# A change to a kernel

A Trainium2 kernel in raw Bass. Each change is traced through the code before it is run; then its result is given, and at the end why.

## The inputs

From the reference program:

~~~python
D_MODEL = 1024
BATCH = 1
SEQ = 1024
DEPTH = 1
DEC_BATCH = 8
DEC_SEQ = 1
PAST_LEN = 2048
PAGE_SIZE = 128
H_A = 4
HD_A = 64
G_B = 4
CHUNK_B = 128
W_B = 256
H_C = 4
HD_C = 64
DILATED_PAIRS = ((128, 1), (512, 4), (2048, 16))
WINDOW_C = 2048
N_BUCKETS = 32
MAX_DIST = 2048
POOL_WINDOWS = (2, 4, 8, 16)
G_D = 4
C_D = 64
POOL_BUF = 15
N_BRANCH = 4
MIX_W = 256
Q_BLOCK = 128
D_IN = 3 * H_A * HD_A + H_A + 2 * W_B + 3 * H_C * HD_C + G_D * C_D
N_EXPERTS = 16
N_GROUPS = 4
TOP_K = 2
D_EXPERT = 256
ALPHA = (2 * DEPTH) ** 0.25
BETA = (8 * DEPTH) ** -0.25
LN_EPS = 1e-5
NEG_INF = -1e30
kernel_name = 'hybrid_fox_gmlp_dilated_pool_moe_step'
~~~

The reference program's inputs, by name, type and shape:

~~~text
x_prompt: float32 [1, 1024, 1024]
x_sample: float32 [8, 1, 1024]
cache_k_a: float32 [1, 160, 128, 4, 64]
cache_v_a: float32 [1, 160, 128, 4, 64]
cache_logf_a: float32 [1, 160, 128, 4]
state_k_c: float32 [1, 8, 2048, 4, 64]
state_v_c: float32 [1, 8, 2048, 4, 64]
state_pool_d: float32 [1, 8, 15, 256]
page_table: int32 [8, 16]
w_in: float32 [1, 1024, 2308]
b_forget: float32 [1, 4]
sgu_ln_g: float32 [1, 256]
sgu_ln_b: float32 [1, 256]
w_spatial: float32 [1, 4, 128, 128]
b_spatial: float32 [1, 4, 128]
t5_table: float32 [32, 4]
w_pool: float32 [1, 4, 64, 64]
pool_scale: float32 [1, 256]
w_gate: float32 [1, 1024, 4096]
b_gate: float32 [1, 4, 1024]
w_branch: float32 [1, 4, 256, 1024]
w_out: float32 [1, 1024, 1024]
ln1_g: float32 [1, 1024]
ln1_b: float32 [1, 1024]
w_router: float32 [1024, 16]
b_router: float32 [16]
w1: float32 [1, 16, 1024, 256]
w3: float32 [1, 16, 1024, 256]
w2: float32 [1, 16, 256, 1024]
ln2_g: float32 [1, 1024]
ln2_b: float32 [1, 1024]
~~~

## The kernel

This version passes the check below. Parts that the changes do not touch are left out, as marked.

~~~python
import math
from contextlib import ExitStack
import numpy as np
import concourse.bass as bass
from concourse import mybir
F32 = mybir.dt.float32
F32R = mybir.dt.float32r
I32 = mybir.dt.int32
U32 = mybir.dt.uint32
ALU = mybir.AluOpType
ACT = mybir.ActivationFunctionType
AX = mybir.AxisListType
P = 128
D = 1024
KD = D // P
# ... lines 16 to 18 left out
TOK = SEQ + NB
# ... lines 20 to 42 left out
RORDER = (8, 0, 1, 2, 3, 4, 5, 6, 7)
# ... lines 44 to 47 left out
def rows(t):
    return P if t < NT else NB
def build(nc, a):
    ctx = ExitStack()
    with ctx:
# ... lines 53 to 66 left out
        def S(name):
            name = GOES_ON.get(name, (name, 0))[0]
            if name not in sems:
                sems[name] = ctx.enter_context(nc.semaphore(name))
            return sems[name]
# ... lines 72 to 74 left out
        XT, OT, MT, RING = 0, TOKB, 2 * TOKB, 3 * TOKB
        RINGB = TOKB + 8192
        QK = RING + RINGB
# ... lines 78 to 83 left out
        mT = at(MT, [P, KD, TOK])
# ... lines 85 to 165 left out
        ps = ctx.enter_context(nc.psum_tensor("ps", [P, 8, 512], F32))
# ... lines 167 to 190 left out
        WORDER = RORDER
# ... lines 192 to 196 left out
        mL = at(MT, [P, KD, TOK], F32R)
        mring = at(QK + 16384, [P, 3, KD, P], F32R)
# ... lines 199 to 227 left out
        for nm, shape, dt in (("before", [P, P], F32), ("ones2", [P, P], F32), ("valid", [P, 9], F32), ("tileno", [P, OVER], F32),
                              ("brow", [P, 16], F32), ("first", [P, 16], F32), ("base", [P, 16], F32), ("token", [P, 9], F32)):
# ... lines 230 to 265 left out
        def emit_sp2(sp):
# ... lines 267 to 281 left out
            for nm in ("before", "valid", "tileno", "first", "base", "token"):
                sp.dma_start(rt[nm][:], a[nm]).then_inc(S("rc"), 16)
            sp.dma_start(rt["brow"][:], a["b_router"].to_broadcast([P, NE])).then_inc(S("rc"), 16)
            def load_x(s):
                t = WORDER[s]
                r = rows(t)
# ... lines 288 to 321 left out
            def store_x1(s):
                t = WORDER[s]
                r = rows(t)
# ... lines 325 to 335 left out
            load_w13(2, a["w13"][1])
            load_w13(3, a["w13"][1])
            sp.wait_ge(S("z"), NT + 1)
            load_w2(0, a["w2"][0])
            load_w2(2, a["w2"][2])
            for s in range(NT - 2, NT + 1):
                store_x1(s)
            sp.wait_ge(S("mask"), len(BATCHES))
            sp.wait_ge(S("lg"), NT + 1)
            sp.wait_ge(S("scat"), 16 * 2 * (NT + 1))
            load_rows(0)
            load_rows(1)
            sp.wait_ge(S("w13l"), N("w13l", 1))
            load_w13(4, a["w13"][2])
            sp.wait_ge(S("routed"), 1)
            load_w2(1, a["w2"][1])
            load_rows(2)
            sp.wait_ge(S("w13l"), N("w13l", 2))
            load_w13(5, a["w13"][2])
            for q in range(NQ):
                if q + 3 < NQ:
                    load_rows(q + 3)
                    src13, src2 = expert(q + 3)
                    for m in (2 * q + 6, 2 * q + 7):
                        sp.wait_ge(S("w13l"), N("w13l", m - 3))
                        load_w13(m, src13)
                if q + 3 < NQ:
                    sp.wait_ge(S("down"), N("down", q + 1))
                    load_w2(q + 3, src2)
            sp.wait_ge(S("w13l"), N("w13l", 2 * NQ))
            sp.wait_ge(S("hid"), N("hid", 2 * NQ))
            sp.dma_start(ln2[:, 0, :], a["ln2_g"].to_broadcast([P, D])).then_inc(S("ln2"), 16)
            sp.dma_start(ln2[:, 1, :], a["ln2_b"].to_broadcast([P, D])).then_inc(S("ln2"), 16)
            for u in range(2):
                sp.wait_ge(S(f"ys{u}"), 16 * (NQ // 2))
            for s in range(NT + 1):
                t = WORDER[s]
                r = rows(t)
                sp.dma_start(acc[0:r, s, 0:D], a["yd"][t * P:t * P + r, :]).then_inc(S(f"yg{s}"), 16)
            for s in range(NT + 1):
                t = WORDER[s]
                sp.wait_ge(S("y_ready"), s + 1)
                dst = a["y_p"][t * P:(t + 1) * P, :] if t < NT else a["y_s"]
                sp.dma_start(dst, acc[0:rows(t), s, 0:D]).then_inc(S("out"), 16)
            sp.wait_ge(S("out"), 16 * (5 + NT + 1))
            for nm in ("st0", "st1"):
                sp.wait_ge(S(nm), 16 * NT)
            for nm in ("out_pool", "out_vc", "out_va", "out_vb"):
                sp.wait_ge(S(nm), 16)
            sp.wait_ge(S("out_lf"), 32)
        def emit_pe2(pe, mm, tr):
            def mm3(out, hi, lo, mhi, mlo, start, stop):
                mm(out, hi, mhi, start=start, stop=False)
                mm(out, hi, mlo, start=False, stop=False)
                return mm(out, lo, mhi, start=False, stop=stop)
            for n in range(4):
                if n:
                    pe.wait_ge(S("os"), N("os", n))
                else:
                    pe.wait_ge(S("x2"), N("x2", 2 * KD))
                with pe.Fori(0, KD // 2) as i:
                    for u in range(2):
                        pe.wait_ge(S("wsplit"), i * 4 + (16 * n + 2 * u + 2))
                        hi, lo = wH[u], wL[:, u, :]
                        for c in range(3):
                            s = ((u + c) % 2) * 2
                            tk = slice(c * CH, (c + 1) * CH)
                            pe.wait_ge(S("mp"), i * 6 + (24 * n + 3 * u + c + 1))
                            for k in range(KD):
                                w = slice(k * P, (k + 1) * P)
                                m = mm3(ps[:, s, 0:CH], hi[:, w], lo[:, w], xH[:, k, tk], xL[:, k, tk], k == 0, k == KD - 1)
                            m.then_inc(S("mg"), 1)
                            if n == 0:
                                pe.wait_ge(S("so"), 3)
                            for f in range(2):
                                w = slice(D + f * P, D + (f + 1) * P)
                                m = mm3(ps[:, s + 1, 0:CH], hi[:, w], lo[:, w], oH[:, n, f, tk], oL[:, n, f, tk], f == 0, f == 1)
                            m.then_inc(S("mb"), 1)
            def y_half(s, n):
                t = WORDER[s]
# ... lines 416 to 425 stand in the diff
                            wo_hi[n][:, k, :], wo_lo[n][:, k, :], k == 0, k == KD - 1)
                if n == 1:
                    m.then_inc(S("y1"), 1)
            def batch_of(s):
                return sum(s >= b1 for _, b1 in BATCHES)
            def x1_transposes(s):
                r = rows(WORDER[s])
                pe.wait_ge(S("x1"), s + 1)
                if s == 0:
                    pe.wait_ge(S("wo"), 48)
                else:
                    pe.wait_ge(S("x1T"), s)
                for k in range(KD):
                    m = tr(ps[:, 4 + k // 4, (k % 4) * P:(k % 4) * P + r], acc[0:r, s, k * P:(k + 1) * P], r)
                m.then_inc(S("x1tr"), 1)
            def logits(s):
                r = rows(WORDER[s])
                pe.wait_ge(S("x1T"), s + 1)
                if s == BATCHES[2][0]:
                    pe.wait_ge(S("near"), 1)
                for k in range(KD):
                    m = mm(ps[0:r, 6 + batch_of(s) % 2, s * NE:(s + 1) * NE], x1T[:, k, 0:r], wr[:, k, :],
                           start=(k == 0), stop=(k == KD - 1))
                m.then_inc(S("lg"), 1)
            def positions(b):
                s0, s1 = BATCHES[b]
                pe.wait_ge(S("mask"), b + 1)
                m_ = rt["chosen"][:, s0:s1, :].rearrange("p t e -> p (t e)")
                w = NE * (s1 - s0)
                mm(ps[:, 6 + b % 2, 256:256 + w], rt["before"][:], m_, start=True, stop=True)
                mm(ps[:, 6 + b % 2, 384:384 + w], rt["ones2"][:], m_, start=True, stop=True).then_inc(S("pos"), 1)
            y_half(0, 0)
            y_half(1, 0)
            y_half(0, 1)
            y_half(1, 1)
            for s in range(2, NT + 1):
                y_half(s, 0)
                if s == 2:
                    x1_transposes(0)
                else:
                    logits(s - 2)
                if s == 7:
                    pe.wait_ge(S("rc"), 112)
                    positions(0)
                y_half(s, 1)
                if s == 2:
                    logits(0)
                x1_transposes(s - 1)
            logits(NT - 1)
            positions(1)
            x1_transposes(NT)
            logits(NT)
            positions(2)
            def x_transposes(q):
                u = q % 2
                pe.wait_ge(S(f"xg{u}"), 16 * (q // 2 + 1))
                for half in range(2):
                    if q >= 1:
                        pe.wait_ge(S("xl"), N("xl", 2 * (q - 1) + half + 1))
                    for k in range(4):
                        m = tr(ps[:, 4 + half, k * P:(k + 1) * P], xg[:, u, (4 * half + k) * P:(4 * half + k + 1) * P])
                    m.then_inc(S("xtr"), 1)
            def hidden(q):
                u = q % 2
                if q >= 2:
                    pe.wait_ge(S("h"), N("h", q - 1))
                for half in range(2):
                    j = (2 * q + half) % 3
                    pe.wait_ge(S("xl"), N("xl", 2 * q + half + 1))
                    pe.wait_ge(S("w13l"), N("w13l", 2 * q + half + 1))
                    for k in range(4):
                        m = mm3(ps[:, u, :], xT_hi[u][:, 4 * half + k, :], xT_lo[u][:, 4 * half + k, :],
                                w13_hi[j][:, k, :], w13_lo[j][:, k, :], half + k == 0, half == 1 and k == 3)
                    m.then_inc(S("hid"), 1)
            def h_transposes(q):
                pe.wait_ge(S("h"), N("h", q + 1))
                if q >= 2:
                    pe.wait_ge(S("hT"), N("hT", q - 1))
                for f in range(2):
                    m = tr(ps[:, 6 + q % 2, f * P:(f + 1) * P], hn[:, q % 2, f * P:(f + 1) * P])
                m.then_inc(S("htr"), 1)
            def down(q):
                u = q % 2
                pe.wait_ge(S("hT"), N("hT", q + 1))
                pe.wait_ge(S(f"w2_{q % 3}"), 16 * (q // 3 + 1))
                for c in range(2):
                    if q >= 1:
                        name = "ya" if c == 0 else "yb"
                        pe.wait_ge(S(name), N(name, q))
                    for f in range(2):
                        m = mm(ps[:, 2 + c, :], hT[:, u, f, :], w2[q % 3][:, f, c * 512:(c + 1) * 512], start=(f == 0), stop=(f == 1))
                    m.then_inc(S("dna" if c == 0 else "down"), 1)
            x_transposes(0)
            x_transposes(1)
            hidden(0)
            h_transposes(0)
            for q in range(NQ):
                if q + 1 < NQ:
                    hidden(q + 1)
                if q + 2 < NQ:
                    x_transposes(q + 2)
                down(q)
                if q + 1 < NQ:
                    h_transposes(q + 1)
        def emit_act2(act):
            act.wait_ge(S("zeroed"), 1)
            xs0 = a["xs"].rearrange("(g n p) (c d) -> g c p n d", p=P, n=2, c=2)
            z0 = zeros[:].rearrange("p (o d) -> p o d", o=1).to_broadcast([P, 2, DX // 2])
            for n in range(4):
                with act.Fori(0, KD // 2) as i:
                    for c in range(2):
                        act.dma_start(xs0[bass.ds(i + 4 * n, 1), c].rearrange("g p n d -> (g p) n d"), z0).then_inc(S("xs0"), 16)
                    for j in range(6):
                        bias = wg[:, j // 3, WM:WM + 1]
                        act.wait_ge(S("mp"), i * 6 + (24 * n + j + 1))
                        act.wait_ge(S("mg"), i * 6 + (24 * n + j + 1))
                        act.activation(sg[:, j % 2, :], ps[:, (j % 2) * 2, 0:CH], ACT.Sigmoid, bias=bias
                                       ).then_inc(S("sgd"), 1)
            def merged_high(s):
                t = WORDER[s]
                r = rows(t)
                if s >= 3:
# ... lines 548 to 554 stand in the diff
                act.copy(wo_hi[1][:, k, :], wo_raw[1][:, k, :]).then_inc(S("wo1h"), 1)
            merged_high(2)
            def evict_x1T(s):
                r = rows(WORDER[s])
                act.wait_ge(S("x1tr"), s + 1)
                if s:
                    act.wait_ge(S("lg"), s)
                act.copy(x1T[:, :, 0:r], ps[:, 4:6, :].rearrange("p a b -> p (a b)").rearrange("p (k r) -> p k r", r=P)[:, :, 0:r]
                         ).then_inc(S("x1T"), 1)
            def scores(b):
                s0, s1 = BATCHES[b]
                act.wait_ge(S("lg"), s1)
                act.wait_ge(S("zeroed"), 2)
                for s in range(s0, s1):
                    r = rows(WORDER[s])
                    if r < P:
                        act.activation(rt["s"][0:r, s, :], ps[0:r, 6 + b % 2, s * NE:(s + 1) * NE], ACT.Sigmoid)
                        s0 = s + 1
                act.activation(rt["s"][:, s0:s1, :].rearrange("p t e -> p (t e)"), ps[:, 6 + b % 2, s0 * NE:s1 * NE], ACT.Sigmoid
                               ).then_inc(S("score"), 1)
            for s in range(NT + 1):
                if s == 2:
                    evict_x1T(0)
                if s >= 2:
                    evict_x1T(s - 1)
                act.wait_ge(S("var"), s + 2)
                act.activation(rv[:, 1:2], rv[:, 0:1], ACT.Sqrt).then_inc(S("sd"), 1)
                if s + 3 <= NT:
                    merged_high(s + 3)
                if s == 5:
                    scores(0)
                if s == 7:
                    scores(1)
            def w13_high(m):
                if m >= 3:
                    act.wait_ge(S("hid"), N("hid", m - 2))
                act.wait_ge(S(f"w13_{m % 4}"), 16 * (m // 4 + 1))
                act.copy(w13_hi[m % 3][:].rearrange("p k n -> p (k n)"), w13_raw[m % 4][:].rearrange("p k n -> p (k n)")
                         ).then_inc(S("w13h"), 1)
            def rows_high(q):
                u = q % 2
                if q >= 2:
                    act.wait_ge(S("hid"), N("hid", 2 * (q - 1)))
                for half in range(2):
                    act.wait_ge(S("xtr"), N("xtr", 2 * q + half + 1))
                    act.copy(xT_hi[u][:, 4 * half:4 * half + 4, :].rearrange("p k r -> p (k r)"), ps[:, 4 + half, :]
                             ).then_inc(S("xh"), 1)
            def silu(q):
                act.wait_ge(S("hid"), N("hid", 2 * (q + 1)))
                if q >= 2:
                    act.wait_ge(S("h"), N("h", q - 1))
                act.activation(hs[:, q % 2, :], ps[:, q % 2, 0:FE], ACT.Silu).then_inc(S("hs"), 1)
            def h_evict(q):
                act.wait_ge(S("htr"), N("htr", q + 1))
                if q >= 2:
                    act.wait_ge(S("down"), N("down", q - 1))
                act.copy(hT[:, q % 2].rearrange("p f r -> p (f r)"), ps[:, 6 + q % 2, 0:2 * P]).then_inc(S("hT"), 1)
            def out_low(q):
                u = q % 2
                act.wait_ge(S("dna"), N("dna", q + 1))
                act.wait_ge(S("xl"), N("xl", 2 * (q + 1)))
                if q >= 2:
                    act.wait_ge(S(f"ys{u}"), 16 * (q // 2))
                act.activation(yo[:, u, 0:512], ps[:, 2, :], ACT.Copy, scale=gt[:, q % 4, 1:2]).then_inc(S("ya"), 1)
            w13_high(0)
            w13_high(1)
            evict_x1T(NT)
            scores(2)
            w13_high(2)
            rows_high(0)
            rows_high(1)
            w13_high(3)
            silu(0)
            h_evict(0)
            for q in range(NQ):
                if q + 2 < NQ:
                    w13_high(2 * q + 4)
                if q + 1 < NQ:
                    silu(q + 1)
                if q + 2 < NQ:
                    rows_high(q + 2)
                    w13_high(2 * q + 5)
                out_low(q)
                if q + 1 < NQ:
                    h_evict(q + 1)
            for s in range(NT + 1):
                r = rows(WORDER[s])
                z = acc[0:r, s, 0:D]
                f = fs[0:r, s % 4]
                if s >= 4:
                    act.wait_ge(S("y_ready"), s - 3)
                act.wait_ge(S(f"yg{s}"), 16)
                act.activation(junk[0:r, :], z, ACT.Identity, accum_out=f[:, 0:1]).then_inc(S("sums"), 1)
                act.wait_ge(S("sums"), 3 * s + 1)
                act.activation(f[:, 1:2], f[:, 0:1], ACT.Copy, scale=-1.0 / D).then_inc(S("sums"), 1)
                act.wait_ge(S("sums"), 3 * s + 2)
                act.activation(junk[0:r, :], z, ACT.Square, bias=f[:, 1:2], accum_out=f[:, 2:3]).then_inc(S("sums"), 1)
                act.wait_ge(S("sums"), 3 * s + 3)
                act.activation(f[:, 3:4], f[:, 2:3], ACT.Sqrt, scale=1.0 / D, bias=epsb[0:r, :]).then_inc(S("sd"), 1)
        def emit_dve2(dve, link, last_norm):
            dve.sem_inc(S("mp"), 2)
            def split_weights(g, wait, high_done):
                dve.wait_ge(S(f"wg{g}"), wait)
                dve.tensor_copy(wH[g][:], wg[:, g, 0:WM]).then_inc(S("wsplit"), 1)
                dve.wait_ge(S("wsplit"), high_done)
                dve.tensor_tensor(wL[:, g, 0:WM], wg[:, g, 0:WM], wH[g][:].bitcast(F32), ALU.subtract
                                  ).then_inc(S("wsplit"), 1)
            def split_out_weights(k, done):
                raw, hi, lo = (w[:, bass.ds(k, 1), :].rearrange("p a n -> p (a n)") for w in (wo_raw[0], wo_hi[0], wo_lo[0]))
                dve.wait_ge(S("wo0"), 32)
                dve.tensor_copy(hi, raw).then_inc(S("wo0h"), 1)
                dve.wait_ge(S("wo0h"), done)
                dve.tensor_tensor(lo, raw, hi.bitcast(F32), ALU.subtract).then_inc(S("wo0s"), 1)
            def merge_weight(i, n, u, last):
                ch = i * 2 + u
                for c in range(3):
                    dst = mT[:, bass.ds(ch, 1), c * CH:(c + 1) * CH].rearrange("p a n -> p (a n)")
                    dve.wait_ge(S("sgd"), i * 6 + (24 * n + 3 * u + c + 1))
                    dve.wait_ge(S("mb"), i * 6 + (24 * n + 3 * u + c + 1))
                    g = sg[:, (u + c) % 2, :]
                    bp = ps[:, ((u + c) % 2) * 2 + 1, 0:CH]
                    if n == 0:
                        dve.tensor_tensor(dst, g, bp, ALU.mult).then_inc(S("mp"), 1)
                    else:
                        dve.tensor_tensor(prod[:], g, bp, ALU.mult).then_inc(S("mp"), 1)
                        dve.wait_ge(S("mp"), i * 6 + (24 * n + 3 * u + c + 3))
                        dve.tensor_tensor(dst, dst, prod[:], ALU.add).then_inc(S("macc"), 1)
                        dve.wait_ge(S("macc"), i * 6 + (24 * (n - 1) + 3 * u + c + 1))
                    if c == 1 and not last:
                        split_weights(1 - u, i * 16 + 16 * (4 * n + u + 1), i * 4 + (16 * n + 2 * u + 3))
                dve.sem_inc(S("merge_free"), 1)
            split_weights(0, 16, 1)
            last_norm()
            dve.wait_ge(S("out_vc"), 16)
            def split_out(n):
                link(dve.tensor_copy(oH[:, n], oT[:, n]))
                return dve.tensor_tensor(oL[:, n], oT[:, n], oH[:, n].bitcast(F32), ALU.subtract)
            split_out(0).then_inc(S("so"), 1)
            dve.wait_ge(S("oD"), 1)
            for n in range(4):
                if n < 3:
                    split_out(n + 1).then_inc(S("os"), 1)
                with dve.Fori(0, KD // 2 - (n == 3)) as i:
                    for u in range(2):
# ... lines 699 to 715 stand in the diff
            dve.memset(epsb[:], EPS / ALPHA ** 2)
            dve.wait_ge(S("rc"), 112)
            dve.tensor_copy(acc[:, :, D + 3], rt["token"][:])
            dve.memset(rt["pre"][:, 0, :], 0.0)
            link(dve.memset(rt["s"][:], 0.0))
            dve.sem_inc(S("zeroed"), 1)
            for k in range(KD):
                dve.wait_ge(S("wo1h"), k + 1)
                dve.tensor_tensor(wo_lo[1][:, k, :], wo_raw[1][:, k, :], wo_hi[1][:, k, :].bitcast(F32), ALU.subtract
                                  ).then_inc(S("wo1s"), 1)
            merged_low(2)
            R = rt
            def normed(s):
                r = rows(WORDER[s])
                dve.wait_ge(S(f"xin{s % 2}"), 16 * (s // 2 + 1))
                dve.wait_ge(S("y1"), s + 1)
                z = acc[0:r, s, 0:D]
                for n in range(2):
                    m = dve.scalar_tensor_tensor(z[:, n * 512:(n + 1) * 512], xin[0:r, s % 2, n * 512:(n + 1) * 512], ALPHA,
                                                 ps[0:r, (s % 2) * 2 + n, :], ALU.mult, ALU.add)
                link(m)
                dve.sem_inc(S("z"), 1)
                for c in range(2):
                    m = dve.bn_stats(st12[0:r, c, :], z[:, c * 512:(c + 1) * 512])
                link(m)
                link(dve.bn_aggr(mv2[0:r, :], st12[0:r].rearrange("p c s -> p (c s)")))
                dve.tensor_scalar(rv[0:r, 0:1], mv2[0:r, 1:2], EPS, None, ALU.add).then_inc(S("var"), 1)
                dve.wait_ge(S("wo"), 48)
                link(dve.scalar_tensor_tensor(z, z, mv2[0:r, 0:1], ln1[0][0:r, :], ALU.subtract, ALU.mult))
                dve.wait_ge(S("sd"), s + 2)
                link(dve.reciprocal(rv[0:r, 0:1], rv[0:r, 1:2]))
                dve.scalar_tensor_tensor(z, z, rv[0:r, 0:1], ln1[1][0:r, :], ALU.mult, ALU.add).then_inc(S("x1"), 1)
            def ranks(v):
                link(dve.memset(cmp[:, 0:v.shape[1]], 0.0))
                for j in range(4):
                    n = v.shape[1]
                    if j < 3:
                        dve.tensor_tensor(cmp[:, 0:n, j + 1:4, j], v[:, :, j:j + 1].to_broadcast([P, n, 3 - j]),
                                          v[:, :, j + 1:4], ALU.is_ge)
                    if j > 0:
                        m = dve.tensor_tensor(cmp[:, 0:n, 0:j, j], v[:, :, j:j + 1].to_broadcast([P, n, j]),
                                              v[:, :, 0:j], ALU.is_gt)
                link(m)
            def per_expert(v, n):
                return v.rearrange("p (o e) -> p o e", o=1).to_broadcast([P, n, NE])
            def per_token(v, n):
                return v.rearrange("p (t o) -> p t o", o=1).to_broadcast([P, n, NE])
            def choose(b):
                s0, s1 = BATCHES[b]
                n, sl = s1 - s0, slice(s0, s1)
                dve.wait_ge(S("rc"), 112)
                dve.wait_ge(S("xs0"), CLEARED)
                dve.wait_ge(S("score"), b + 1)
                link(dve.tensor_tensor(R["sel"][:, sl], R["s"][:, sl], per_expert(R["brow"][:], n), ALU.add))
                sel4 = R["sel"][:, sl].rearrange("p t (g e) -> p (t g) e", g=4)
                cho4 = R["chosen"][:, sl].rearrange("p t (g e) -> p (t g) e", g=4)
                ranks(sel4)
                link(dve.tensor_reduce(cho4, cmp[:, 0:4 * n], AX.X, ALU.add))
                link(dve.tensor_scalar(cho4, cho4, 1.5, None, ALU.is_lt))
                link(dve.tensor_tensor(R["tmp"][:, sl], R["sel"][:, sl], R["chosen"][:, sl], ALU.mult))
                link(dve.tensor_reduce(R["gsc"][:, sl].rearrange("p t g -> p (t g)"),
                                       R["tmp"][:, sl].rearrange("p t (g e) -> p (t g) e", g=4), AX.X, ALU.add))
                ranks(R["gsc"][:, sl])
                link(dve.tensor_reduce(R["gin"][:, sl], cmp[:, 0:n], AX.X, ALU.add))
                link(dve.tensor_scalar(R["gin"][:, sl], R["gin"][:, sl], 0.5, None, ALU.is_lt))
                link(dve.tensor_tensor(R["gin"][:, sl], R["gin"][:, sl], R["valid"][:, sl].rearrange("p (t o) -> p t o", o=1)
                                       .to_broadcast([P, n, 4]), ALU.mult))
                dve.tensor_tensor(cho4, cho4, R["gin"][:, sl].rearrange("p t g -> p (t g)").rearrange("p (n o) -> p n o", o=1)
                                  .to_broadcast([P, 4 * n, 4]), ALU.mult).then_inc(S("mask"), 1)
                dve.wait_ge(S("mask"), b + 1)
                link(dve.tensor_tensor(R["tmp"][:, sl], R["chosen"][:, sl], per_expert(R["first"][:], n), ALU.mult))
                link(dve.tensor_reduce(R["top"][:, sl], R["tmp"][:, sl], AX.X, ALU.max))
                link(dve.tensor_tensor(R["oh0"][:, sl], R["tmp"][:, sl], per_token(R["top"][:, sl], n), ALU.is_equal))
                link(dve.tensor_tensor(R["oh1"][:, sl], R["chosen"][:, sl], R["oh0"][:, sl], ALU.subtract))
                link(dve.tensor_tensor(R["gate"][:, sl], R["s"][:, sl], R["chosen"][:, sl], ALU.mult))
                link(dve.tensor_reduce(R["gsum"][:, sl], R["gate"][:, sl], AX.X, ALU.add))
                link(dve.tensor_tensor(R["gate"][:, sl], R["gate"][:, sl], R["oh0"][:, sl], ALU.mult))
                link(dve.tensor_reduce(R["g0"][:, sl], R["gate"][:, sl], AX.X, ALU.add))
                link(dve.tensor_scalar(R["grec"][:, sl], R["gsum"][:, sl], 1e-30, ALPHA, ALU.max, ALU.mult))
                link(dve.reciprocal(R["grec"][:, sl], R["grec"][:, sl]))
                link(dve.tensor_tensor(R["gsum"][:, sl], R["gsum"][:, sl], R["g0"][:, sl], ALU.subtract))
                link(dve.tensor_tensor(R["g0"][:, sl], R["g0"][:, sl], R["gsum"][:, sl], ALU.subtract))
# ... lines 798 to 800 left out
            def place(b):
                s0, s1 = BATCHES[b]
                n, sl = s1 - s0, slice(s0, s1)
# ... lines 804 to 839 left out
            def far_slots():
                inc = R["inc"][:, 0, :]
                link(dve.tensor_tensor(R["so"][:], inc, R["nt"][:], ALU.subtract))
                link(dve.tensor_scalar(R["so"][:], R["so"][:], float(P), float(NE * P - P), ALU.mult, ALU.add))
                link(dve.tensor_tensor(R["tmp"][:], R["rank"][:], per_expert(R["so"][:], NT + 1), ALU.add))
                link(dve.tensor_tensor(R["tmp"][:], R["tmp"][:], R["near"][:], ALU.subtract))
# ... lines 846 to 849 left out
                pick(R["tmp"], R["slotO"], slice(0, NT + 1))
                dve.sem_inc(S("far"), 1)
            for s in range(NT + 1):
                normed(s)
                if s + 3 <= NT:
                    merged_low(s + 3)
# ... lines 856 to 861 left out
            def w13_low(m):
                dve.wait_ge(S("w13h"), N("w13h", m + 1))
                raw, lo, hi = (w[:].rearrange("p k n -> p (k n)") for w in (w13_raw[m % 4], w13_lo[m % 3], w13_hi[m % 3]))
                dve.tensor_tensor(lo, raw, hi.bitcast(F32), ALU.subtract).then_inc(S("w13l"), 1)
            def rows_low(q):
# ... lines 867 to 875 left out
                for half in range(2):
                    dve.wait_ge(S("xh"), N("xh", 2 * q + half + 1))
                    dve.tensor_tensor(xT_lo[u][:, 4 * half:4 * half + 4, :].rearrange("p k r -> p (k r)"),
                                      ps[:, 4 + half, :],
                                      xT_hi[u][:, 4 * half:4 * half + 4, :].bitcast(F32).rearrange("p k r -> p (k r)"), ALU.subtract).then_inc(S("xl"), 1)
# ... lines 881 to 913 left out
            def finish(s):
                r = rows(WORDER[s])
# ... lines 916 to 924 left out
        def emit_pool2(pool):
            def scatter(slots, s, c, bound, sem):
                r = rows(WORDER[s])
# ... lines 928 to 1047 left out
        def _(pe):
# ... lines 1049 to 1051 left out
            def project(chunk, t):
# ... lines 1053 to 1060 left out
                r = rows(t)
                for k in range(KD):
                    if t == NT:
                        for g in range(4):
                            c = slice(g * cw // 4, (g + 1) * cw // 4)
# ... lines 1066 to 1098 left out
            for t in range(NT + 1):
                if t >= 2:
                    pe.wait_ge(S("obT"), t - 1)
                r = rows(t)
# ... lines 1103 to 1292 left out
            for g in range(4):
                if g >= 2:
                    pe.wait_ge(S("dn"), g - 1)
                col = slice(W + 64 * g, W + 64 * g + 64)
# ... lines 1297 to 1302 left out
            for t in range(NT + 1):
# ... lines 1304 to 1307 left out
                r = rows(t)
# ... lines 1309 to 1335 left out
        def _(act):
            def evict(chunk, t):
                j = pj_index(chunk, t)
                act.wait_ge(S("proj"), j + 1)
                r = rows(t)
# ... lines 1341 to 1461 left out
        def _(dve):
            n_chain = [0]
            def link(ins):
                n_chain[0] += 1
                ins.then_inc(S("dve_chain"), 1)
                dve.wait_ge(S("dve_chain"), n_chain[0])
# ... lines 1468 to 1485 left out
            for i, t in enumerate(TILE_ORDER):
                r = rows(t)
# ... lines 1488 to 1495 left out
            for t in range(NT + 1):
                r = rows(t)
                v = uv[0:r, t, W:2 * W]
                link(dve.tensor_scalar(v, v, mv[0:r, t, 0:1], rs[0:r, t:t + 1], ALU.subtract, ALU.mult))
# ... lines 1500 to 1511 left out
            def to_oT(n_branch, sem_in, sem_out):
                for t in range(NT + 1):
                    r = rows(t)
# ... lines 1515 to 1567 left out
            link(dve.scalar_tensor_tensor(lf[:], fa[:], 0.0, fal[:], ALU.min, ALU.subtract))
# ... lines 1569 to 1664 left out
            def softmax_step(step):
# ... lines 1666 to 1668 left out
                elif step == "spread":
                    dve.wait_ge(S("dmb"), 1)
                    link(dve.tensor_copy(mrow[:], ps[:, 5, 0:32]))
                    dve.tensor_tensor(sA[:], sA[:], mA, ALU.subtract).then_inc(S("dsh"), 1)
# ... lines 1673 to 1705 left out
            def decode_softmax(br, s, before_total, between):
# ... lines 1707 to 1715 left out
                dve.tensor_tensor(s[:], s[:], mb, ALU.subtract).then_inc(S("dsh"), 1)
# ... lines 1717 to 1739 left out
            for g, w in enumerate(WINDOWS):
                v = spool[0:NB, 16 - w:16, 64 * g:64 * g + 64].rearrange("p w c -> p c w")
                link(dve.tensor_reduce(sd[0:NB, 64 * g:64 * g + 64], v, AX.X, ALU.add))
                link(dve.scalar_tensor_tensor(sd[0:NB, 64 * g:64 * g + 64], sd[0:NB, 64 * g:64 * g + 64], 1.0 / w,
                                              spool[0:NB, 15, 64 * g:64 * g + 64], ALU.mult, ALU.subtract))
# ... lines 1745 to 1758 left out
        def _(pool):
# ... lines 1760 to 1831 left out
            def split_x(k, n):
                pool.tensor_copy(xH[:, k, :], xT[:, k, :]).then_inc(S("x2"), 1)
                pool.wait_ge(S("x2"), N("x2", 2 * n + 1))
                pool.tensor_tensor(xL[:, k, :], xT[:, k, :], xH[:, k, :].bitcast(F32), ALU.subtract).then_inc(S("x2"), 1)
# ... lines 1836 to 1946 left out
~~~

## The check

Each version is built for the chip and then run in the instruction-level simulator with its race detector on. The run must end, and the outputs must be finite and agree with the reference within bounds. A version can fail by a data race, a semaphore race, a deadlock, NaN or inf, wrong values, a read of memory that it has not written, or a refusal by the build. The simulator fills memory that was never written with NaN and refuses most reads of bytes that still belong to an earlier tile.

## Change 1, to the kernel above

~~~diff
--- before.py
+++ after.py
@@ -416,10 +416,12 @@
                 r = rows(t)
                 if s >= 2:
                     pe.wait_ge(S("z"), s - 1)
-                pe.wait_ge(S("mlo"), s + 1)
+                pe.wait_ge(S("mlo"), s + 2 if s else 1)
                 if n == 0:
                     pe.wait_ge(S("wo0s"), 8)
                 for k in range(KD):
+                    if s == 0 and n == 0 and k == KD - 1:
+                        pe.wait_ge(S("mlo"), 2)
                     if n == 1 and s == 0:
                         pe.wait_ge(S("wo1s"), k + 1)
                     m = mm3(ps[0:r, (s % 2) * 2 + n, :], mring[:, s % 3, k, 0:r], mL[:, k, t * P:t * P + r],
@@ -548,7 +550,6 @@
                     act.wait_ge(S("y1"), s - 2)
                 act.copy(mring[:, s % 3, :, 0:r], mT[:, :, t * P:t * P + r]).then_inc(S("mhi"), 1)
             act.wait_ge(S("merged"), 1)
-            merged_high(0)
             merged_high(1)
             for k in range(KD):
                 act.wait_ge(S(f"wo1_{k // 4}"), 16)
@@ -699,17 +700,25 @@
                         merge_weight(i, n, u, False)
                         if n == 3:
                             split_out_weights(i * 2 + u, i * 2 + (u + 1))
-            for u in range(2):
-                merge_weight(KD // 2 - 1, 3, u, u == 1)
-                split_out_weights(KD - 2 + u, KD - 1 + u)
+            def first_tile(chunks):
+                t = WORDER[0]
+                r = rows(t)
+                hi, m = mring[:, 0, chunks, 0:r], mT[:, chunks, t * P:t * P + r]
+                link(dve.tensor_copy(hi, m))
+                dve.tensor_tensor(mL[:, chunks, t * P:t * P + r], m, hi.bitcast(F32), ALU.subtract).then_inc(S("mlo"), 1)
+            merge_weight(KD // 2 - 1, 3, 0, False)
+            split_out_weights(KD - 2, KD - 1)
+            split_out_weights(KD - 1, KD)
+            first_tile(slice(0, KD - 1))
+            merge_weight(KD // 2 - 1, 3, 1, True)
             dve.sem_inc(S("merged"), 1)
+            first_tile(slice(KD - 1, KD))
             def merged_low(s):
                 t = WORDER[s]
                 r = rows(t)
-                dve.wait_ge(S("mhi"), s + 1)
+                dve.wait_ge(S("mhi"), s)
                 m = mT[:, :, t * P:t * P + r]
                 dve.tensor_tensor(mL[:, :, t * P:t * P + r], m, mring[:, s % 3, :, 0:r].bitcast(F32), ALU.subtract).then_inc(S("mlo"), 1)
-            merged_low(0)
             merged_low(1)
             dve.memset(rt["ones2"][:], 1.0)
             dve.memset(rv[:], 1.0)
~~~

### Trace

1. The diff, hunk by hunk.
- Hunk 1 (TensorE, `y_half`): the wait on `mlo` becomes `s + 2 if s else 1`. A wait `mlo >= 2` is added before k = 7 of `y_half(0, 0)`.
- Hunk 2 (ScalarE): `merged_high(0)` is removed, with one increment of `mhi` and the write of `mring[:, 0]`.
- Hunk 3 (VectorE): the new `first_tile(chunks)` writes `mring[:, 0, chunks, 0:r]` and `mL[:, chunks, ...]` and increments `dve_chain` and `mlo`. `split_out_weights(7, 8)` moves ahead of the last `merge_weight`. `merged_low` waits for `mhi >= s`, and `merged_low(0)` is removed.

2. Numbers. `WORDER[0]` = 8, and `rows(8)` = `NB` for NT = 8 tiles of 128 and NB = 8. TOK = 1032, so three column groups give CH = 344. The first tile covers columns 1024 to 1032, inside c = 2 (688 to 1032). `mT` and `mL` are both `at(MT, ...)`, so the subtract in `first_tile` works in place, input and output on the same elements. `mring` sits at `QK + 16384`, 3 × 8 × 128 × 4 = 12288 bytes; slot 0 is its first 4096.

3. Count of `mhi`. ScalarE now increments once each for `merged_high(1)`, `(2)`, then `(s + 3)`, so `merged_high(s)` brings it to s. `merged_low(s)` waits for `mhi >= s`: 1 for s = 1, 5 for s = 5, 8 for s = 8. The counts match.

4. Count of `mlo`. `first_tile(0:7)` gives 1, `first_tile(7:8)` gives 2, `merged_low(1)` gives 3, `merged_low(8)` gives 10. TensorE waits for 1 at s = 0, for 2 before k = 7, for 3 at s = 1 and for 10 at s = 8. `y_half(0, 1)` waits only for 1, but comes after the wait for 2 on the same queue. All printed increments come from VectorE, so each value has one source.

5. Are chunks 0 to 6 of `mT` final when `first_tile(0:7)` reads them? For n = 3 the loop runs i = 0, 1, 2 and covers chunks 0 to 5; `merge_weight(3, 3, 0, False)` covers chunk 6. Each add is followed by `dve.wait_ge(S("macc"), ...)`, which for i = 3, u = 0, c = 2 is 18 + 48 + 3 = 69, the count of adds so far. Chunk 7 ends with a wait for 72 before `first_tile(7:8)`. Both reads are closed by those waits, and `link` orders the copy before the subtract.

6. Deadlock through the moved split? `split_out_weights(7, 8)` waits on the DMA semaphore `wo0 >= 32` and on its own `wo0h >= 8`. Neither depends on the last merge, since the loop already passed the `wo0` wait. The totals of `wo0h` and `wo0s` remain 8. TensorE reaches `y_half` only after its last merge matmuls, whose weights come from the `split_weights` at c = 1 of `merge_weight(3, 3, 0, False)`, issued before `first_tile`. No cycle forms.

7. PSUM. `wo0s >= 8` and `mlo >= 1` are now both met before the last `merge_weight`. Does `y_half(0, 0)` write a bank still in use? It writes `ps[0:8, 0, :]`. For u = 1 the gate bank is `((u + c) % 2) * 2`: 2, 0, 2 for c = 0, 1, 2, with branch banks 3, 1, 3. The last user of bank 0 is ScalarE's sigmoid for j = 4. TensorE's wait before c = 2 is `mp >= 18 + 72 + 3 + 2 + 1 = 96`. `mp` starts at 2, so 96 is the 94th product, j = 3. The product for j = 4 would bring 97.

8. That j = 3 product waited for `sgd >= 94`, which covers the sigmoid of j = 3 on bank 2. The sigmoid of j = 4, `act.activation(sg[:, j % 2, :], ps[:, (j % 2) * 2, 0:CH], ...)`, reads bank 0 and increments `sgd` to 95. It waits for `mp >= 95` and `mg >= 95`.

9. What does TensorE wait for between the matmuls of j = 4 and the write to bank 0? The waits are `mp >= 96`, then in `y_half(0, 0)` `mlo >= 1` and `wo0s >= 8`; the `z` wait is skipped for s < 2. `mlo = 1` and `wo0s = 8` are raised after `merge_weight(3, 3, 0)`, which saw only `sgd >= 93`. `mp = 96` carries `sgd >= 94`. None carries `sgd >= 95`. In the old code `mlo >= 1` came from `merged_low(0)`, behind the last merge and its wait `sgd >= 96`, and that closed the bank. The new wait for 2 comes only before k = 7.

10. So the 21 matmuls for k = 0 to 6 write bank 0, partitions 0 to 7, columns 0 to 511, while nothing orders them after ScalarE's read of bank 0, columns 0 to 343, all partitions. The bytes overlap. The Trainium skill, page "PSUM — Partial Sum Buffer", states that the hardware does not arbitrate when two engines touch one bank and quadrant, so a semaphore must separate them. In time, the 30 matmuls of j = 5 lie between, so the sigmoid will usually finish first and the values may come out right; the ordering is still missing on every schedule, which is what a race detector tracks. The head of `y_half` before line 416 shows only `t = WORDER[s]`, so no unseen wait closes it.

11. Bank 1. `y_half(0, 1)` writes it and VectorE read it at j = 4; the wait `mlo >= 2` precedes that write. `y_half(1, 0)` on bank 2 waits for `mlo >= 3`, behind `sgd >= 96`. Both are closed.

12. Earlier use of the `mring` bytes. The write to slot 0 now happens before `merged`, while TensorE still reads `wH`, `wL`, `xH`, `xL`, `oH` and `oL` for chunk 7. Their addresses are in lines left out, so an overlap with `QK + 16384` cannot be decided.

13. Reuse of slot 0. `merged_high(3)` waits for `y1 >= 1`, raised by the last matmul of `y_half(0, 1)`, which follows `mlo >= 2`. Matmuls complete in program order per the Trainium skill, page "TensorE: Matmul & The Clock Gate", so the slot is free.

14. Operands. The slices are static, `[128, 7, 8]` and `[128, 1, 8]`, in SBUF from partition 0, with the F32 to F32R copy that `split_weights` also uses on VectorE. No memory is added, and every chunk of slot 0 is written before its k is read.

15. Weighing. The counts of `mhi`, `mlo` and `wo0s` agree, and no cycle or illegal operand appears. The one fault in the printed lines is the write to bank 0 by `y_half(0, 0)` against the sigmoid of j = 4 in the last trip, unordered because TensorE sees only `mp >= 96`. A possible overlap at `mring` would be a race as well. The forecast is a data race on PSUM bank 0.

Verdict before the run: it fails with a data race (chance of passing: 7 in 100).

### Result

The version failed with a data race.

~~~text
PsumBankConflict: PSUM bank conflict (core 0): PE WRITE(ps) and the earlier Activation READ(ps) both use PSUM bank 0, partitions 0-31, and nothing orders them: the earlier instruction is Activation instruction #372 and engine PE is only synchronized with Activation instructions through #371.
Prior Instruction I-7664 : ACT Activation wait:S[mg]>=R[Activation_tmp_7660] out=[dt.float32@b90_173312_138_set:[[688, 128], [1, 344]]] in=[dt.float32@ps_set:[[4096, 128], [1, 344]], dt.float32@b86_177664_134_set+2561:[[2562, 128], [1, 1]], 1, 0] func=ActivationFunctionType.Sigmoid  update:S[sgd]++1
Current Instruction I-4622 :  PE Matmult wait:S[wo0s]>=8 out=[dt.float32@ps_set:[[4096, 8], [1, 512]]] in=[dt.float32r@b96_140288_144_set:[[4096, 128], [1, 512]], dt.float32r@b99_156672_147_set:[[3072, 128], [1, 8]]] start_tensor_calc=True stop_tensor_calc=False tile_size=(128, 32) tile_position=(0, 0) 
~~~

## Trying a fix

Steps 9 and 10 found it: Activation #372, I-7664, is the sigmoid of j = 4; PE's I-4622, `y_half(0, 0)`, is synchronized only through #371, j = 3. A repair must supply `sgd >= 95` (15 × 6 + 5) before that first matmul; `mlo` stays early.

~~~diff
--- before.py
+++ after.py
@@ -457,4 +457,5 @@
                 mm(ps[:, 6 + b % 2, 256:256 + w], rt["before"][:], m_, start=True, stop=True)
                 mm(ps[:, 6 + b % 2, 384:384 + w], rt["ones2"][:], m_, start=True, stop=True).then_inc(S("pos"), 1)
+            pe.wait_ge(S("sgd"), 95)
             y_half(0, 0)
             y_half(1, 0)
~~~

The 95th sigmoid is the last reader of bank 0, so waiting for its completion orders the write. It needs only earlier matmuls and `mp >= 95`, so no cycle forms; the 96th increment follows on ScalarE in order. Banks 1 and 2 were already closed by `mlo`. The remaining risk is a hidden conflict on `mring` or a left-out line, which seems small because the failing run had already passed `mlo >= 1`. Chance of passing: 87 in 100.

The patched version passed the check.

The run confirms that `sgd >= 95` before the first `y_half(0, 0)` closes the race in the simulator; the patched version was not run on a chip. The patch cures the fault: it waits for the completion of that read alone. It keeps the early `first_tile` and gives up only the possibility that `y_half(0, 0)` starts before that sigmoid ends. The hunks of the change were run only together.

## Why change 1 failed

The rule comes from the PSUM page that step 10 names: two engines that use one bank and quadrant must be ordered by a semaphore. In the original kernel `merged_low(0)` raised `mlo` to 1 and `split_out_weights(7, 8)` raised `wo0s` to 8, both behind the last merge and its wait `sgd >= 96`, so either of TensorE's two waits protected the bank. The change let both counts be reached before that merge.

On a chip only timing separates the pair: 6 + 30 = 36 matmuls follow `mg` = 95. If they overlap, the skill page reports `PSUM_COLLISION` and mostly wrong reads; how often this happens was not run.

The trace in hindsight. Steps 7 to 10 decided it, and they hold.

Step 2 inferred NT, NB and CH from left-out lines; the message agrees with 8 partitions and 344 columns. Step 14 took the F32R type of `wH` from left-out lines; the build accepted the copy. Step 12 left a `mring` overlap open. The patched version keeps that early write and the race detector raised nothing, which settles it for the check.

To carry over. When a change lets an engine start a phase on an earlier semaphore value, list, for each PSUM bank and quadrant that the phase uses, the last access by each other engine, read or write. Compute whether the remaining waits still carry the semaphore count that marks the end of that access.
